# A change to a kernel

A Trainium2 kernel in raw Bass. Each change is traced through the code before it is run; then its result is given, and at the end why.

## The inputs

From the reference program:

~~~python
D_MODEL = 1024
BATCH = 1
SEQ = 256
DEPTH = 1
N_META = 16
GDN_HEADS = 8
GDN_DK = 128
GDN_DV = 128
CONV_WIDTH = 4
CHUNK = 64
ATT_HEADS = 8
ATT_KV_HEADS = 2
ATT_HD = 128
ATT_GROUP = ATT_HEADS // ATT_KV_HEADS
IDX_HEADS = 8
IDX_HD = 64
TOPK_MAX = 256
Q_BLOCK = 128
ROPE_THETA = 10000.0
D_FF = 4 * D_MODEL
EPS = 1e-6
GDN_QK_W = GDN_HEADS * GDN_DK
GDN_V_W = GDN_HEADS * GDN_DV
ATT_Q_W = ATT_HEADS * ATT_HD
ATT_KV_W = ATT_KV_HEADS * ATT_HD
SPLITS = (GDN_QK_W, GDN_QK_W, GDN_V_W, GDN_V_W, GDN_HEADS, GDN_HEADS,
          ATT_Q_W, ATT_KV_W, ATT_KV_W, IDX_HEADS * IDX_HD, IDX_HD, IDX_HEADS,
          D_MODEL, D_MODEL)
N_IN = sum(SPLITS)
DEPTH_2 = 2
HEAD_DIM = 64
MIX_HEADS = 12
MIX_WIDTH = MIX_HEADS * HEAD_DIM
MEM_HEADS = 4
MEM_WIDTH = MEM_HEADS * HEAD_DIM
MEM_LEN = 256
CONV_WIDTH_2 = 3
ROPE_DIM = HEAD_DIM // 4
ROPE_THETA_2 = 500000.0
MOBA_BLOCK = 256
MOBA_TOPK = 3
MOBA_Q_CHUNK = 16
D_FF_2 = 2816
N_EXPERTS = 8
TOP_K = 2
LN_EPS = 1e-5
def setup_inputs(seed=0):
    out = dict(first_inputs(seed))
    for name, value in second_inputs(seed + 1).items():
        if name != "x":
            out[name + "_2"] = value
    return out
def setup_inputs(seed=0):
    import zlib
    import numpy as np
    out = dict(_drawn_inputs(seed))
    spreads = {}
    factors = {'post_mlp_norm': 2.806}
    for name, (base, spread) in spreads.items():
        noise = np.random.default_rng([zlib.crc32(name.encode()), seed]).standard_normal(out[name].shape)
        drawn = base * np.exp(spread * noise) if base else spread * noise
        out[name] = jnp.asarray(drawn.astype(out[name].dtype))
    for name, factor in factors.items():
        out[name] = (out[name] * factor).astype(out[name].dtype)
    return out
~~~

## The kernel

This version passes the check below. Parts that the changes do not touch are left out, as marked.

~~~python
from contextlib import ExitStack
import numpy as np
import concourse.bass as bass
from concourse import mybir
F32 = mybir.dt.float32
F32R = mybir.dt.float32r
I32 = mybir.dt.int32
U32 = mybir.dt.uint32
ALU = mybir.AluOpType
ACT = mybir.ActivationFunctionType
AX = mybir.AxisListType.X
P = 128
NM = 16
SEQ = 256
T = NM + SEQ
NRAW, NHI = 6, 4
BLK = 2048
NBIG = 8
RNG = NRAW * BLK + 2 * 8 * T
ARN = 26472
NEG = -1e30
TAKEN = -3e38
C_IN = dict(gq=0, gk=1024, gv=2048, gz=3072, gb=4096, ga=4104, aq=4112, ak=5136, av=5392,
            iq=5648, ik=6160, iw=6224, gate_a=6232, gate_b=7256)
def shape_constants():
# ... lines 26 to 43 left out
    for name, dim in (("A", 128), ("I", 64)):
        inv = f(10000.0) ** (-np.arange(0, dim, 2, dtype=f) / f(dim))
        ang = pos[None, :] * inv.astype(f)[i % (dim // 2)][:, None]
        out["cos" + name] = np.cos(ang).astype(f)
        out["sin" + name] = np.where(s % dim < dim // 2, -np.sin(ang), np.sin(ang)).astype(f)
# ... lines 49 to 107 left out
        self.turn, self.held, self.at, self.kept = 0, {}, {}, []
# ... lines 109 to 118 left out
        self.at[key] = b
# ... lines 120 to 127 left out
class Pair:
    def __init__(self, hi, lo):
        self.hi, self.lo = hi, lo
class Weights:
    def __init__(self, tag):
        self.tag, self.blocks, self.at, self.slot, self.before = tag, [], {}, [], []
    def add(self, name, parts, shape):
        self.at[name] = len(self.blocks)
# ... lines 136 to 143 left out
def program(nc, A, cst, out):
    off, ncst = layout()
    ctx = ExitStack()
    with ctx:
        sems = {}
        def sem(name):
            if name not in sems:
                sems[name] = ctx.enter_context(nc.semaphore(name))
            return sems[name]
        def sb(name, shape, dt=F32):
            return ctx.enter_context(nc.sbuf_tensor(name, shape, dt))
        arena = sb("arena", [P, ARN])
        ring = sb("ring", [P, RNG])
        ring_r = nc.alloc_sbuf_tensor_at("ring_r", [P, RNG], F32R, offset=nc.lookup_mloc("ring").addr)
        arena_r = nc.alloc_sbuf_tensor_at("arena_r", [P, ARN], F32R, offset=nc.lookup_mloc("arena").addr)
        hi_ring = sb("hi_ring", [P, NHI * BLK], F32R)
        C = sb("consts", [P, ncst])
        vec = sb("vec", [P, 224])
        sm = sb("sm", [P, 512])
        posi = sb("posi", [P, SEQ], I32)
        ix = sb("ix", [P, 2, 8], U32)
        flag = sb("flag", [P, 1], I32)
        bank = [ctx.enter_context(nc.psum_tensor(f"bank{i}", [P, 512], F32)) for i in range(8)]
        counts = Counts()
        plays, banks = emit(A, cst, out, sem, counts, off, arena, arena_r, ring, ring_r, hi_ring, C, vec, sm, posi, ix, flag, bank)
        idle = Idle()
        for play in plays:
            play(idle)
        counts.rewind()
        for b in banks:
            b.rewind()
        pe, dve, act, pool, sp = plays
        block = ctx.enter_context(nc.Block())
        @block.tensor
        def _(e):
            pe(e)
        @block.vector
        def _(e):
            dve(e)
        @block.scalar
        def _(e):
            act(e)
        @block.gpsimd
        def _(e):
            pool(e)
        @block.sync
        def _(e):
            sp(e)
def emit(A, cst, out, sem, counts, off, arena, arena_r, ring, ring_r, hi_ring, C, vec, sm, posi, ix, flag, bank):
    def cc(name, a=0, b=None):
        o, n = off[name]
        return C[:, o + a:o + (n if b is None else b)]
    def shaped(a, dims):
        if len(dims) == 2:
            return a.rearrange("p (a b) -> p a b", a=dims[0])
        if len(dims) == 3:
            return a.rearrange("p (a b c) -> p a b c", a=dims[0], b=dims[1])
        return a
    def at(o, *dims, of=arena):
        n = int(np.prod(dims))
        assert o + n <= ARN, o + n
        return shaped(of[:, o:o + n], dims)
    def pair_at(o, *dims):
        n = int(np.prod(dims))
        return Pair(at(o, *dims, of=arena_r), at(o + n, *dims, of=arena_r))
    def flat(a):
        return a.rearrange("p a b -> p (a b)")
    def bc(ap, n):
        return ap.unsqueeze(1).to_broadcast([P, n, P])
    smtop = [0]
    def small(n):
        a = sm[:, smtop[0]:smtop[0] + n]
        smtop[0] += n
        assert smtop[0] <= 512
# ... lines 218 to 224 stand in the diff
    def whole(v):
        return v
    W, WO = Weights("w"), Weights("o")
    win = A["w_in"][0]
    def weigh(name, w, c0, ncols):
        for g in range(ncols // 256):
            W.add((name, g), [(whole, source(w, 0, 8, c0 + 256 * g, 256))], (8, 256))
    def weigh_rows(name, w, KT):
        for hf in range(2):
            for k0 in range(0, KT, 4):
                nk = min(4, KT - k0)
                W.add((name, hf, k0), [(whole, source(w, k0, nk, 512 * hf, 512))], (nk, 512))
    UPS = [(512 * j, 512, 4) for j in range(5)] + [(2560, 256, 8)]
    def weigh_experts(of):
        for x in range(8):
            up, down = A["w_gu_moe_2"][0, x], A["w_down_moe_2"][0, x]
            for j, (c0, n, nk) in enumerate(UPS):
                for side in range(2):
                    for k0 in range(0, 8, nk):
                        of.add(("up", x, j, side, k0), [(whole, source(up, k0, nk, 2816 * side + c0, n))], (nk, n))
            for f in range(0, 22, 2):
                of.add(("down", x, f), [(whole, down[f * P:(f + 2) * P, :].rearrange("(k p) n -> p k n", p=P))], (2, 1024))
    for name in ("gk", "gq", "gv", "gz"):
        weigh(name, win, C_IN[name], 1024)
    W.blocks[0] = ([(lambda v, h=h: v[:, 4 * h:4 * h + 4, :], source(win, 4 * h, 4, C_IN["gk"], 256)) for h in range(2)], (8, 256))
    weigh("iq", win, C_IN["iq"], 512)
    W.add(("ik", 0), [(lambda v: v[:, :, 0:64], source(win, 0, 8, C_IN["ik"], 64)),
                      (lambda v: v[:, :, 64:128], source(win, 0, 8, C_IN["ik"], 64))], (8, P))
    weigh("ak", win, C_IN["ak"], 256)
    weigh("av", win, C_IN["av"], 256)
    for name in ("aq", "gate_a", "gate_b"):
        weigh(name, win, C_IN[name], 1024)
    weigh("wa", A["w_branch_gdn"][0], 0, 1024)
    weigh("wb", A["w_branch_dsa"][0], 0, 1024)
    weigh_rows("wo", A["w_out"][0], 8)
    weigh(("mk", 0), A["w_mem_kv_2"][0], 0, 256)
    weigh(("mv", 0), A["w_mem_kv_2"][0], 256, 256)
    weigh("mlp_up", A["w_up"][0], 0, 4096)
    weigh_rows("mlp_dn", A["w_down"][0], 32)
    weigh("uc", A["w_in_a_2"][0], 768, 768)
    weigh("uh", A["w_in_a_2"][0], 1536, 768)
    weigh(("qm", 0), A["w_in_a_2"][0], 2304, 256)
    weigh("ub", A["w_in_a_2"][0], 0, 768)
    weigh_rows(("o", 0), A["w_o_2"][0], 8)
    for j in range(11):
        W.add(("dg", j), [(whole, source(A["w_gu_dense_2"][0], 0, 8, 256 * j, 256))], (8, 256))
        W.add(("du", j), [(whole, source(A["w_gu_dense_2"][0], 0, 8, 2816 + 256 * j, 256))], (8, 256))
    weigh_rows("dd", A["w_down_dense_2"][0], 22)
    weigh("kx", A["w_kv_shared_2"], 0, 768)
    weigh("vx", A["w_kv_shared_2"], 768, 768)
    weigh("qx", A["w_q_b_2"][0], 0, 768)
    weigh(("qm", 1), A["w_q_b_2"][0], 768, 256)
    weigh_rows(("o", 1), A["w_o_2"][1], 8)
    first_expert = len(W.blocks)
    weigh_experts(W)
    weigh_experts(WO)
    W.place(first_expert, NRAW, [NRAW, NRAW + 1] + [(first_expert + j) % NRAW for j in range(NRAW)])
    WO.place(0, NRAW, list(range(NBIG)))
    def halves(i, of):
        k, n = of.blocks[i][1]
        a, b = of.slot[i] * BLK, (i % NHI) * BLK
        return Pair(shaped(hi_ring[:, b:b + k * n], (k, n)), shaped(ring_r[:, a:a + k * n], (k, n)))
    def sp_blocks(q, of):
        for i, (parts, (k, n)) in enumerate(of.blocks):
            a = of.slot[i] * BLK
            slot = shaped(ring[:, a:a + k * n], (k, n))
            if of.before[i] is not None:
                q.wait_ge(("used", of.tag, of.before[i]))
            elif of.slot[i] >= NRAW and of is W:
                q.wait_ge(("end", "tokens", "pe"))
            if i == 0 and of is W:
                for h, (pick, src) in enumerate(parts):
# ... lines 297 to 302 left out
    def act_high(q, upto, of=None):
        of = of or W
        for i in range(q.cast.get(of.tag, 0), min(upto, len(of.blocks) - 1) + 1):
            m = int(np.prod(of.blocks[i][1]))
            a, b = of.slot[i] * BLK, (i % NHI) * BLK
# ... lines 308 to 312 left out
    POOL_LOW = [W.at["aq", 2], W.at["aq", 3], W.at["gate_a", 0]]
    def dve_low(q, upto, of=None):
        of = of or W
        for i in range(q.cast.get(of.tag, 0), min(upto, len(of.blocks) - 1) + 1):
            m = int(np.prod(of.blocks[i][1]))
            a, b = of.slot[i] * BLK, (i % NHI) * BLK
# ... lines 319 to 322 left out
            q.e.tensor_tensor(ring_r[:, a:a + m], ring[:, a:a + m], hi_ring[:, b:b + m].bitcast(F32), ALU.subtract).then_inc(*q.did(("lo", of.tag, i)))
    def pool_low(q, i):
        m = int(np.prod(W.blocks[i][1]))
        a, b = W.slot[i] * BLK, (i % NHI) * BLK
        q.wait_ge(("hi", W.tag, i))
        q.e.tensor_tensor(ring_r[:, a:a + m], ring[:, a:a + m], hi_ring[:, b:b + m].bitcast(F32), ALU.subtract).then_inc(*q.did(("lo", W.tag, i)))
# ... lines 329 to 342 left out
                t = mm3(q, ps[:, 0:n], (w.hi[:, k, m * P:(m + 1) * P], w.lo[:, k, m * P:(m + 1) * P]),
                        (x.hi[:, k, x0:x0 + n], x.lo[:, k, x0:x0 + n]), k == 0, k == 7)
            t.then_inc(*q.did(("ps", tile, j), *([("used", W.tag, i)] if m == many - 1 else [])))
            yield j
    def pe_linear(q, name, g, tile, x, x0, n, ready, after=None):
        for j in pe_tiles(q, name, g, tile, x, x0, n, ready):
            if after is not None:
                after(j)
    def pe_opening(q, parts, x, x0, n, ready):
        tiles = []
        for name, g, tile in parts:
            i = W.at[name, g]
            w = halves(i, W)
            q.wait_ge(("lo", W.tag, i))
            for m in range(2):
                tiles.append((B.take(q, tile, 2 * g + m), w, m, [("ps", tile, 2 * g + m)] + ([("used", W.tag, i)] if m else [])))
        for k in range(8):
            q.wait_ge(*ready(k))
            for ps, w, m, ends in tiles:
                t = mm3(q, ps[:, 0:n], (w.hi[:, k, m * P:(m + 1) * P], w.lo[:, k, m * P:(m + 1) * P]),
                        (x.hi[:, k, x0:x0 + n], x.lo[:, k, x0:x0 + n]), k == 0, k == 7)
                if k == 7:
                    t.then_inc(*q.did(*ends))
    def pe_tokens(q, name, g, tile, x, ready, c):
        i = W.at[name, g]
        w = halves(i, W)
        q.wait_ge(("lo", W.tag, i))
        ps = B.take(q, tile, 2 * g + c)
        for k in range(8):
            q.wait_ge(*ready(k))
            t = mm3(q, ps[:, 0:256], (x.hi[:, k, c * P:(c + 1) * P], x.lo[:, k, c * P:(c + 1) * P]), (w.hi[:, k, :], w.lo[:, k, :]), k == 0, k == 7)
        t.then_inc(*q.did(("ps", tile, 2 * g + c), *([("used", W.tag, i)] if c else [])))
    def act_root_ahead(q):
        q.e.activation(idle1, one1, ACT.Sqrt).then_inc(*q.did())
    def dve_split(q, hi, lo, src, event, *done):
        q.wait_ge(event)
        q.e.tensor_tensor(lo, src, hi.bitcast(F32), ALU.subtract).then_inc(*q.did(*done))
    def act_split(q, hi, src, event, *done):
        q.wait_ge(event)
        q.e.copy(hi, src).then_inc(*q.did(*done))
    xin, min_, rows = at(0, 2, 1024), at(2048, 1024)[0:NM, :], at(3072, 2, P)
    squares, ss, ss1 = [at(3328 + 1024 * j, 1024) for j in range(3)], small(3), small(2)
    wr = shaped(small(64), (8, 8))
    dtb, alog = small(8), small(8)
    eps6, eps5, one1, idle1, neg1 = small(1), small(1), small(1), small(1), small(1)
    bwr = shaped(sm[:, smtop[0]:smtop[0] + 64], (8, 8))
    aT, g3, b3, iw = small(24), small(24), small(24), small(16)
    na, ea = small(24), small(24)
    gG, gB, GC, GL = small(17), small(17), small(17), small(17)
    eg, ekt, egl, nbe = small(17), small(17), small(17), small(17)
    gmb, hm = small(16), small(16)
    vrows, nvec = {"conv_w": 128}, 0
    for key, n in VECTORS:
        vrows[key] = nvec
        nvec += n
    def vcol(name, i):
        return vec[:, vrows[name] + i:vrows[name] + i + 1]
    gq, gk, gv = at(0, 8, T), at(2176, 8, T), at(4352, 8, T)
    D, DT = at(2176, 17, P), at(4352, 17, P)
    dec, AT, nkb, kta, vb = [at(6528 + 2176 * j, 17, P) for j in range(5)]
    S1, S2 = at(17408, 8, P), at(18432, 8, P)
    MTs, Ys = [at(23400 + 512 * j, 4, P) for j in range(3)], [at(24936 + 512 * j, 4, P) for j in range(3)]
    metaMT, metaY = at(23040, P), at(23168, P)
    blocks, first_blocks = at(19456, 16, 16), at(19712, 16, 16)
    turnedU, turnedZ, zprod = at(19712, 512), at(20224, 256), at(2176, 256)
    zrows, zblocks, ident16 = at(2432, 256), at(3712, 16, 16), small(16)
    ebs = [S1[:, 0:4, :], S1[:, 4:8, :], S2[:, 2:6, :], at(22528, 4, P)]
    kmeta, vmeta = S2[:, 0, :], S2[:, 1, :]
    smallT = at(23040, T)
    wsm, wsmall = at(6400, 8, 24), pair_at(6592, 8, 24)
    l2sq = [at(19456 + SEQ * j, SEQ) for j in range(8)]
    metasq = at(21504, P)
    rk, gBr, qs, rh = small(17), small(17), small(16), small(16)
# ... lines 416 to 426 stand in the diff
    swapped = {("ik",): at(15168, T)}
    swapped |= {("iq", j): at(14080 + T * j, SEQ) for j in range(4)}
    swapped |= {("ak", j): at(13056 + T * j, T) for j in range(2)}
# ... lines 430 to 442 stand in the diff
    yT = at(10752, 8, SEQ)
    late, later = off["Us"][0], off["cosA"][0]
# ... lines 445 to 464 stand in the diff
    ixf, sel, ge, posm, cnt = at(8272, 2, 8), at(8288, 2, 8), at(8304, 2, 8), at(8320, 2, 8), at(8336, 8)
    lgT = at(8344, SEQ)
    pm = at(8600, 2, 2 * P, of=arena_r)
    gs = at(9112, 8)
    ST = [at(9624 + 256 * j, SEQ, of=arena_r) for j in range(4)]
    xs2 = pair_at(10648, 8, 2 * P)
    hh, hp = at(14744, 2816), pair_at(17560, 22, P)
    acc, moe_gains = at(2048, 2, 1024), at(0, 2, 1024)
    lparts, lmv, linv = at(9128, 24), at(9152, 4), at(9156, 2)
    wsum, wbias, shift = small(8), small(8), small(2)
    ye = pair_at(0, 1024)
    fin, last_gb, last_sq = at(13824, 2, 1024), at(10648, 2, 1024), at(4096, 1024)
    vx4 = vx.rearrange("p a (h d) -> p a h d", d=65)
    alpha = float(4 ** 0.25)
    def sp_first(q):
        q.e.dma_start(C[:, 0:2 * P], cst[:, 0:2 * P]).then_inc(*q.landed("in_ident", ("in", "ident")))
        q.e.dma_start(min_, A["meta_tokens"]).then_inc(*q.landed("in_meta", ("in", "meta")))
        for a in range(2):
            q.e.dma_start(xin[:, a, :], A["x"][0, a * P:(a + 1) * P, :]).then_inc(*q.landed(f"in_x{a}", ("in", "x", a)))
        q.e.dma_start(rows[0:nvec, 0, :], A["vectors"][0:nvec, :]).then_inc(*q.landed("in_vec"))
        q.e.dma_start(rows[0:96, 1, :], A["vectors"][nvec:nvec + 96, :]).then_inc(*q.landed("in_vec", ("in", "vec")))
        q.e.dma_start(wsm, A["gate_weights"].rearrange("p (k n) -> p k n", n=24)).then_inc(*q.landed("in_small", ("in", "small")))
    def sp_smalls(q):
        q.e.dma_start(dtb, A["dt_bias"].to_broadcast([P, 8])).then_inc(*q.landed("in_gate"))
        q.e.dma_start(alog, A["a_log"].to_broadcast([P, 8])).then_inc(*q.landed("in_gate", ("in", "gate")))
        q.e.dma_start(posi[:, :], A["positions_2"].to_broadcast([P, SEQ])).then_inc(*q.landed("in_pos", ("in", "pos")))
        q.e.dma_start(wr, A["w_router_2"][0].rearrange("(k p) n -> p k n", p=P)).then_inc(*q.landed("in_router", ("in", "router")))
    def sp_consts(q):
        q.e.dma_start(C[:, 2 * P:], cst[:, 2 * P:]).then_inc(*q.landed("in_const", ("in", "const")))
    def first_half(h, of):
        return of[:, 1024 * h:1024 * h + 1024]
    def pe_turn_token(q, k):
        q.wait_ge(("unit", 0), ("unit", 1), ("unit", 2))
        hT = B.take(q, "hT", k)
        q.e.transpose(hT[:, 0:NM], min_[:, k * P:(k + 1) * P], cc("ident")[0:NM, 0:NM])
        q.e.transpose(hT[:, NM:NM + P], xin[:, 0, k * P:(k + 1) * P], ident)
        q.e.transpose(hT[:, NM + P:T], xin[:, 1, k * P:(k + 1) * P], ident).then_inc(*q.did(("ps", "hT", k)))
    def pe_stir(q, name, n):
        ps = B.take(q, "stir", name)
        for _ in range(n):
            q.e.matmul(ps[:, 0:P], ident, ident, start=True, stop=True).then_inc(*q.did())
    def pe_load(q):
        q.wait_ge(("in", "ident"))
        pe_stir(q, 0, 10)
        for j, n in ((0, nvec), (1, 96)):
            q.wait_ge(("in", "vec"))
            ps = B.take(q, "rows", j)
            q.e.transpose(ps[:, 0:n], rows[0:n, j, :], cc("ident")[0:n, 0:n]).then_inc(*q.did(("ps", "rows", j)))
        pe_stir(q, 1, 9)
        for k in range(6):
            pe_turn_token(q, k)
        w = halves(0, W)
        tiles = [B.take(q, "gk", m) for m in range(2)]
        for k in range(8):
            q.wait_ge(("lo", "half", k // 4), ("x", "n", k))
            for m in range(2):
                t = mm3(q, tiles[m][:, 0:T], (w.hi[:, k, m * P:(m + 1) * P], w.lo[:, k, m * P:(m + 1) * P]), (nX.hi[:, k, :], nX.lo[:, k, :]), k == 0, k == 7)
                if k == 7:
                    t.then_inc(*q.did(("ps", "gk", m), *([("used", W.tag, 0)] if m else [])))
            if k < 2:
                pe_turn_token(q, k + 6)
        ps = B.take(q, "small", 0)
        q.wait_ge(("lo", "small"))
        for k in range(8):
            t = mm3(q, ps[0:24, 0:T], (wsmall.hi[:, k, :], wsmall.lo[:, k, :]), (nX.hi[:, k, :], nX.lo[:, k, :]), k == 0, k == 7)
        t.then_inc(*q.did(("ps", "small")))
        q.mark("load")
    def act_load(q):
        q.wait_ge(("eps",))
        act_root_ahead(q)
        for a, x in ((2, min_), (0, xin[:, 0, :])):
            n = x.shape[0]
            q.wait_ge(("in", "x", 0) if a == 0 else ("in", "meta"))
            q.e.activation(squares[a][0:n, :], x, ACT.Square, accum_out=ss[0:n, a:a + 1]).then_inc(*q.did(("sums", a)))
        q.wait_ge(("in", "x", 1))
        q.e.activation(squares[1][:, 0:512], xin[:, 1, 0:512], ACT.Square, accum_out=ss1[:, 0:1]).then_inc(*q.did(("half", "sums")))
# ... lines 541 to 548 left out
        for k in range(8):
            q.wait_ge(("ps", "hT", k), ("vec", 0))
            q.e.activation(nX.hi[:, k, :], B("hT", k)[:, 0:T], ACT.Copy, scale=vcol("pre_mix_norm", k)).then_inc(*q.did(("xhi", "n", k)))
# ... lines 552 to 556 left out
    def dve_load(q):
# ... lines 558 to 572 left out
        q.e.tensor_tensor(first_half(0, ring_r), first_half(0, ring), first_half(0, hi_ring).bitcast(F32), ALU.subtract).then_inc(*q.did(("lo", "half", 0)))
        q.cast[W.tag] = 1
        for k in range(8):
            q.wait_ge(("xhi", "n", k))
            q.e.scalar_tensor_tensor(out=nX.lo[:, k, :], in0=B("hT", k)[:, 0:T], scalar=vcol("pre_mix_norm", k), in1=nX.hi[:, k, :].bitcast(F32), op0=ALU.mult, op1=ALU.subtract).then_inc(*q.did(("x", "n", k)))
# ... lines 578 to 580 left out
                q.e.tensor_tensor(wsmall.lo, wsm, wsmall.hi.bitcast(F32), ALU.subtract).then_inc(*q.did(("lo", "small")))
        dve_low(q, 1)
        q.mark("load")
    def pool_load(q):
# ... lines 585 to 588 left out
        q.e.tensor_tensor(first_half(1, ring_r), first_half(1, ring), first_half(1, hi_ring).bitcast(F32), ALU.subtract).then_inc(*q.did(("lo", "half", 1)))
# ... lines 590 to 637 left out
            q.e.tensor_tensor(aT[0:n, 8 * c:8 * c + 8], ps[0:n, 8:16], dtb[0:n, :], ALU.add).then_inc(*q.did(("at", c)))
# ... lines 639 to 847 left out
    def pe_delta_in(q):
        for i in range(1, 4):
            for j in pe_tiles(q, "gk", i, "gk", nX, 0, T, xn):
# ... lines 851 to 856 left out
        for i in range(4):
            for j in pe_tiles(q, "gq", i, "gq", nX, 0, T, xn):
# ... lines 859 to 877 left out
        for i in range(4):
            pe_linear(q, "gv", i, "gv", nX, 0, T, xn)
# ... lines 880 to 997 left out
    def dve_substitute(q, i):
# ... lines 999 to 1001 left out
        prod = shaped(zprod[:, 0:2 * (8 - c0) * n], (2, 8 - c0, n))
# ... lines 1003 to 1072 left out
    def pe_base(q):
        for r in range(4):
            for j in pe_tiles(q, "gz", r, "gz", nX, NM, SEQ, xn):
# ... lines 1076 to 1195 left out
    AQ = [(("aq", j), aq[:, j, :]) for j in range(8)]
# ... lines 1197 to 1199 left out
    def pe_scan(q):
# ... lines 1201 to 1213 left out
        for c in range(2):
            for hp in range(0, 8, 4):
# ... lines 1216 to 1225 left out
                pe_linear(q, name, r, name, nX, x0, n, xn)
# ... lines 1227 to 1336 left out
    def act_heads_split(q, r):
        act_split(q, flat(yg.hi[:, 2 * r:2 * r + 2, :]), flat(oT[:, 2 * r:2 * r + 2, :]), ("onorm", r), ("yghi", r))
    def dve_heads_split(q, r):
        two = slice(2 * r, 2 * r + 2)
        dve_split(q, flat(yg.hi[:, two, :]), flat(yg.lo[:, two, :]), flat(oT[:, two, :]), ("yghi", r), ("yg", r))
# ... lines 1342 to 1370 left out
    def sp_swap_queries(q, r):
        q.wait_ge(("end", "scan", "pe"))
        for j in (2 * r, 2 * r + 1):
            sp_swap(q, f"aq{j}", [("aq", j)], aq[:, j, :], swapped["aq", j], 128, 64, ("raw", "aq", j))
# ... lines 1375 to 1393 left out
    def pe_index_in(q):
        for j in pe_tiles(q, "av", 0, "av", nX, 0, T, xn):
# ... lines 1396 to 1399 left out
        for r in range(4):
            for j in pe_tiles(q, "aq", r, "aq", nX, NM, SEQ, xn):
# ... lines 1402 to 1419 left out
    def act_index_in(q):
# ... lines 1421 to 1430 left out
        act_high(q, W.at["aq", 0] + 2)
        act_raw(q, "aq", 0, aq[:, 0, :], QN)
        act_scores(q, 12, 16)
        act_heads_root(q)
        act_raw(q, "aq", 1, aq[:, 1, :], QN)
        for r in range(1, 4):
            if r == 2:
                act_heads_rows(q)
            act_high(q, W.at["aq", r] + 2)
            for j in (2 * r, 2 * r + 1):
                act_raw(q, "aq", j, aq[:, j, :], QN)
# ... lines 1442 to 1475 left out
    def dve_index_in(q):
# ... lines 1477 to 1481 left out
        dve_ropes(q, [(("aq", 0), aq[:, 0, :], cc("sinA", NM))])
        dve_ropes(q, [(("aq", j), aq[:, j, :], cc("sinA", NM)) for j in range(1, 4)])
        q.mark("index")
    def dve_ropes_between(q):
        for a in (4, 6):
            for j in (a, a + 1):
                dve_rope_sin(q, ("aq", j), cc("sinA", NM))
            for j in (a, a + 1):
                dve_rope_add(q, ("aq", j), aq[:, j, :])
            yield
    def pool_index_in(q):
# ... lines 1493 to 1501 left out
        pool_rope(q, ("aq", 0), aq[:, 0, :], cc("cosA", NM))
        pool_low(q, POOL_LOW[2])
        for j in range(1, 4):
            pool_rope(q, ("aq", j), aq[:, j, :], cc("cosA", NM))
        for j in range(4, 8):
            pool_rope(q, ("aq", j), aq[:, j, :], cc("cosA", NM))
# ... lines 1508 to 1584 left out
    def dve_attention(q, H, filler=iter(())):
        nm, N = H.name, len(H.items)
        for i in range(N + 6):
            if 0 <= i - 5 < N and H.get(i - 5)[1]:
                u, o = H.get(i - 5)[0], (i - 5) // 2
                q.wait_ge(("ohi", nm, o), *([("yg", (o - 1) // 2)] if o else []))
# ... lines 1591 to 1614 left out
    dsa = Heads("dsa", [dict(q=aq[:, h, :], k=ak[:, h // 4, :], v=lambda j, h=h: av[:, j, (h // 4) * P:(h // 4 + 1) * P],
                             bias=lambda qt: mb[:, qt, 0:NM + P * (qt + 1)], nk=lambda qt: NM + P * (qt + 1), hd=P, p0=0,
                             out=(yd.hi[:, h, :], yd.lo[:, h, :]), t=[("roped", "aq", h), ("roped", "ak", h // 4), ("av", 2)]) for h in range(8)],
# ... lines 1618 to 1620 left out
    def pe_branch_gates(q):
        for name, dst in GATED:
            for r in range(4):
                yield from pe_tiles(q, name, r, name, nX, NM, SEQ, xn)
# ... lines 1625 to 1658 left out
    def pe_merge(q):
        for r in range(4):
            pe_linear(q, "wa", r, "wa", yg, 0, SEQ, lambda k: [("yg", k // 2)])
        for r in range(4):
            pe_linear(q, "wb", r, "wb", yd, 0, SEQ, lambda k: [("out", "dsa", k)])
        q.mark("merge")
    def act_merge(q):
# ... lines 1666 to 1668 left out
        for r in range(4):
            act_high(q, W.at["wb", r] + 2)
            for j in (2 * r, 2 * r + 1):
                if j == 0:
                    q.wait_all("dsa")
                act_split(q, mg.hi[:, j, :], gate_b[:, j, :], ("merged", j), ("mghi", j))
        q.mark("merge")
    def dve_merge(q):
# ... lines 1677 to 1682 left out
        for r in range(4):
            dve_low(q, W.at["wb", r] + 2)
            for j in (2 * r, 2 * r + 1):
# ... lines 1686 to 1690 left out
                if j:
                    dve_split(q, mg.hi[:, j - 1, :], mg.lo[:, j - 1, :], gate_b[:, j - 1, :], ("mghi", j - 1), ("mg", j - 1))
        dve_split(q, mg.hi[:, 7, :], mg.lo[:, 7, :], gate_b[:, 7, :], ("mghi", 7), ("mg", 7))
# ... lines 1694 to 1696 left out
    def sp_x_again(q):
        q.wait_all("dsa")
        q.e.dma_start(xin2, A["x"][0].rearrange("(a p) d -> p a d", p=P)).then_inc(*q.landed("in_x2", ("in", "x2")))
# ... lines 1700 to 1708 left out
    def sp_memory(q):
        q.wait_ge(("ps", "wa", 7))
        q.e.dma_start(memin, A["mem_2"][0].rearrange("(a p) d -> p a d", p=P)).then_inc(*q.landed("in_mem", ("in", "mem")))
# ... lines 1712 to 1718 left out
    def memT_ready(k):
        return [("memT", k - k % 2)]
# ... lines 1721 to 1729 left out
    def pe_later_keys(q, m, ks):
# ... lines 1731 to 1733 left out
        for k in ks:
            t = mm3(q, ps[:, 0:SEQ], (w.hi[:, k, :], w.lo[:, k, :]), (memT.hi[:, k, :], memT.lo[:, k, :]), k == 0, k == 7)
# ... lines 1736 to 1741 left out
    def act_later_values(q):
        q.wait_ge(("used", W.tag, W.at["dd", 1, 4]))
        for h in range(2):
            q.wait_ge(("in", "mv", h))
            q.e.copy(flat(mv_later[h].hi), flat(mv_raw[h])).then_inc(*q.did(("hi", "mv", h)))
    def dve_later_values(q):
        for h in range(2):
            dve_split(q, flat(mv_later[h].hi), flat(mv_later[h].lo), flat(mv_raw[h]), ("hi", "mv", h), ("lo", "mv", h))
    def pe_later_values(q, c, ks):
        ps = B.take(q, ("mv", 1), c) if ks[0] == 0 else B(("mv", 1), c)
        q.wait_ge(("lo", "mv", 0), ("lo", "mv", 1))
        for k in ks:
            w, x = mv_later[k // 4], slice(c * P, (c + 1) * P)
            t = mm3(q, ps[:, 0:SEQ], (memT.hi[:, k, x], memT.lo[:, k, x]), (w.hi[:, k % 4, :], w.lo[:, k % 4, :]), k == 0, k == 7)
# ... lines 1756 to 1826 left out
    def act_weighed(q, ln, bufs, ks):
        for k in ks:
            act_split(q, X.hi[:, k, :], bufs[k % 4], ("q", ln, k), ("xhi", ln, k))
    def dve_weighed(q, ln, bufs, ks, gain, offset=None):
        for k in list(ks) + [ks[-1] + 1]:
# ... lines 1832 to 1841 left out
            if k - 1 in ks:
                q.wait_ge(("q", ln, k - 1))
                dve_split(q, X.hi[:, k - 1, :], X.lo[:, k - 1, :], bufs[(k - 1) % 4], ("xhi", ln, k - 1), ("x", ln, k - 1))
# ... lines 1845 to 1872 left out
    def pe_mix(q):
        for key, k0 in pe_rows(q, "wo", 8, "wo", mg, lambda k: [("mg", k)]):
            if key == (0, 1) and k0 == 4:
                q.wait_ge(("in", "mem"))
                pe_turned(q, "memT", memin)
        pe_linear(q, ("mk", 0), 0, ("mk", 0), memT, 0, SEQ, memT_ready)
        pe_tokens(q, ("mv", 0), 0, ("mv", 0), memT, memT_ready, 0)
        pe_norm(q, "x2", n2)
        pe_tokens(q, ("mv", 0), 0, ("mv", 0), memT, memT_ready, 1)
        q.mark("mix")
    def act_mix(q):
        for hf, k0, nk in row_blocks("wo", 8):
# ... lines 1885 to 1887 left out
            if (hf, k0) == (1, 0):
                for k in range(0, 8, 2):
                    act_split(q, flat(memT.hi[:, k:k + 2, :]), B("memT", k), ("ps", "memT", k), ("memThi", k))
# ... lines 1891 to 1909 left out
    def dve_mix(q):
        for hf, k0, nk in row_blocks("wo", 8):
# ... lines 1912 to 1914 left out
            if (hf, k0) == (1, 0):
                for k in range(0, 8, 2):
                    dve_split(q, flat(memT.hi[:, k:k + 2, :]), flat(memT.lo[:, k:k + 2, :]), B("memT", k), ("memThi", k), ("memT", k))
                    B.drop(("memT", k), ("memT", k))
            if k0 == 4:
                for c in range(2):
                    for r in (2 * hf, 2 * hf + 1):
                        dve_row_gains(q, "wo", r, c, mix, mix_gain)
                    if hf:
                        q.wait_ge(("in", "x2"))
                        dve_rows_normed(q, "wo", c, mix, mix_sq, r_mix, xin2, ("x2",))
# ... lines 1926 to 1944 left out
    def pe_mlp(q):
        pe_opening(q, [("mlp_up", r, "mlp_up") for r in range(2)], X, 0, SEQ, lambda k: [("x", "x2", k)])
        for r in range(2, 16):
            pe_linear(q, "mlp_up", r, "mlp_up", X, 0, SEQ, lambda k: [("x", "x2", k)])
        finish(pe_rows(q, "mlp_dn", 32, "mlp_dn", u_, lambda k: [("u", k)]))
# ... lines 1950 to 1952 left out
    def act_mlp(q):
        for r in range(16):
# ... lines 1955 to 1957 left out
            for j in (2 * r, 2 * r + 1):
# ... lines 1959 to 1961 left out
                q.e.activation(ut[j % 4], B("mlp_up", j)[:, 0:SEQ], ACT.Relu).then_inc(*q.did(("relu", j)))
                B.drop(("mlp_up", j), ("relu", j))
                if j:
                    act_split(q, u_.hi[:, j - 1, :], ut[(j - 1) % 4], ("usq", j - 1), ("uhi", j - 1))
        act_split(q, u_.hi[:, 31, :], ut[31 % 4], ("usq", 31), ("uhi", 31))
        for hf, k0, nk in row_blocks("mlp_dn", 32):
# ... lines 1968 to 1970 left out
            if (hf, k0) == (1, 0):
                q.wait_ge(("angle",))
                q.e.activation(sin2, ang, ACT.Sin).then_inc(*q.did(("sin2",)))
                q.e.activation(kf, ang, ACT.Sin, scale=0.5).then_inc(*q.did(("sinhalf",)))
            if k0 == 28:
                if hf:
                    act_root_ahead(q)
                for c in range(2):
                    for r in (2 * hf, 2 * hf + 1):
                        act_row_squares(q, "mlp_dn", r, c, dn_junk, dn_sq)
                    if hf:
                        act_row_root(q, "mlp_dn", c, r_dn)
        for k in range(0, 8, 2):
            act_split(q, X.hi[:, k:k + 2, :], B("turned", "x3", k).rearrange("p (a t) -> p a t", a=2), ("ps", "turned", "x3", k), ("xhi", "x3", k))
        act_memory(q, 1, (0,))
        q.mark("mlp")
    def dve_mlp(q):
        for r in range(16):
            dve_low(q, W.at["mlp_up", r] + 2)
            for j in (2 * r, 2 * r + 1):
                q.wait_ge(("relu", j))
                q.e.tensor_tensor(ut[j % 4], ut[j % 4], ut[j % 4], ALU.mult).then_inc(*q.did(("usq", j)))
                if j:
                    dve_split(q, u_.hi[:, j - 1, :], u_.lo[:, j - 1, :], ut[(j - 1) % 4], ("uhi", j - 1), ("u", j - 1))
        dve_split(q, u_.hi[:, 31, :], u_.lo[:, 31, :], ut[31 % 4], ("uhi", 31), ("u", 31))
        for hf, k0, nk in row_blocks("mlp_dn", 32):
# ... lines 1997 to 2001 left out
            if (hf, k0) == (1, 12):
                q.wait_ge(("sinhalf",))
                q.e.tensor_tensor(kf, kf, kf, ALU.mult).then_inc(*q.did(("halfsq",)))
                q.wait_ge(("halfsq",))
                q.e.tensor_scalar(cos2, kf, -2.0, 1.0, ALU.mult, ALU.add).then_inc(*q.did(("cos2",)))
            if k0 == 28:
                for c in range(2):
                    for r in (2 * hf, 2 * hf + 1):
                        dve_row_gains(q, "mlp_dn", r, c, dn, dn_gain)
                    if hf:
                        dve_rows_normed(q, "mlp_dn", c, dn, dn_sq, r_dn, xr, ("z", "x3"))
        for k in range(0, 8, 2):
            dve_split(q, X.hi[:, k:k + 2, :], X.lo[:, k:k + 2, :], B("turned", "x3", k).rearrange("p (a t) -> p a t", a=2), ("xhi", "x3", k), ("x", "x3", k))
# ... lines 2015 to 2018 left out
    def dve_angles(q):
        two_pi, n = 2 * np.pi, [0]
        def step():
            n[0] += 1
            return q.did(("ang", n[0]), ("angle",))
        q.wait_ge(("in", "pos"), ("u", 31))
        q.e.tensor_copy(ang, posi[:, :]).then_inc(*step())
        q.wait_ge(("ang", n[0]))
        q.e.tensor_scalar(ang, ang, cc("inv2"), None, ALU.mult).then_inc(*step())
        for big in (4096.0, 1.0):
# ... lines 2029 to 2035 left out
            q.wait_ge(("ang", n[0]))
            q.e.tensor_scalar(kf, ang, float(1.0 / (two_pi * big)), None, ALU.mult).then_inc(*step())
            q.wait_ge(("ang", n[0]))
            q.e.tensor_copy(posi[:, :], kf).then_inc(*step())
            q.wait_ge(("ang", n[0]))
            q.e.tensor_copy(kf, posi[:, :]).then_inc(*step())
            for part in parts:
                q.wait_ge(("ang", n[0]))
                q.e.scalar_tensor_tensor(out=ang, in0=kf, scalar=-part, in1=ang, op0=ALU.mult, op1=ALU.add).then_inc(*step())
        for cmp_, sgn in ((ALU.is_gt, -two_pi), (ALU.is_lt, two_pi)):
            q.wait_ge(("ang", n[0]))
            q.e.tensor_scalar(kf, ang, float(np.pi) if sgn < 0 else -float(np.pi), float(sgn), cmp_, ALU.mult).then_inc(*step())
            q.wait_ge(("ang", n[0]))
            q.e.tensor_tensor(ang, ang, kf, ALU.add).then_inc(*step())
        q.wait_ge(("ang", n[0]))
        q.e.tensor_scalar(ang, ang, 3.1415925, -3.1415925, ALU.min, ALU.max).then_inc(*step())
# ... lines 2052 to 2152 left out
    def act_pairs(q, H):
        nm, N = H.name, len(H.items)
        for i in range(N + 8):
# ... lines 2156 to 2172 left out
            if 0 <= i - 7 < N and (i - 7) % 2:
                u, qt = H.get(i - 7)[0:2]
                n, k = (i - 7) // 2, u["k2"]
                act_split(q, mix2.hi[:, k:k + 2, qt * P:(qt + 1) * P], B(nm, "ot", n)[:, 0:SEQ].rearrange("p (e t) -> p e t", e=2), ("ps", nm, "ot", n), ("ohi", nm, n))
            yield
    def dve_pairs(q, H):
        nm, N = H.name, len(H.items)
        for i in range(N + 9):
# ... lines 2181 to 2203 left out
            if 0 <= i - 8 < N and (i - 8) % 2:
                u, qt = H.get(i - 8)[0:2]
                n, k, part = (i - 8) // 2, u["k2"], slice(qt * P, (qt + 1) * P)
                dve_split(q, mix2.hi[:, k:k + 2, part], mix2.lo[:, k:k + 2, part], B(nm, "ot", n)[:, 0:SEQ].rearrange("p (e t) -> p e t", e=2), ("ohi", nm, n), ("mix2", nm, k, qt))
                B.drop((nm, "ot", n), ("mix2", nm, k, qt))
# ... lines 2209 to 2215 left out
    def paired(nm, k):
        return [("mix2", nm, k - k % 2, qt) for qt in range(2)]
# ... lines 2218 to 2223 left out
    def pe_layer0(q):
        pe_opening(q, [("uc", r, "uc") for r in range(2)], X, 0, SEQ, x3)
        pe_linear(q, "uc", 2, "uc", X, 0, SEQ, x3)
        for r in range(3):
            pe_linear(q, "uh", r, "uh", X, 0, SEQ, x3)
        pe_linear(q, ("qm", 0), 0, ("qm", 0), X, 0, SEQ, x3)
        pairs = pe_pairs(q, mem0)
        for r in range(3):
            pe_linear(q, "ub", r, "ub", X, 0, SEQ, x3, lambda j: advance(pairs, 2))
        finish(pe_rows(q, ("o", 0), 8, "o0", mix2, lambda k: [("mix2", k)] if k < 6 else paired("mem0", k)))
# ... lines 2234 to 2238 left out
    def act_layer0(q):
# ... lines 2240 to 2250 left out
        for r in range(3):
            act_high(q, W.at["ub", r] + 2)
            for j in (2 * r, 2 * r + 1):
                act_split(q, mix2.hi[:, j, :], uc[:, j, :], ("ub", j), ("mix2hi", j))
# ... lines 2255 to 2263 left out
    def dve_layer0(q):
# ... lines 2265 to 2282 left out
        for r in range(3):
            dve_low(q, W.at["ub", r] + 2)
            for j in (2 * r, 2 * r + 1):
# ... lines 2286 to 2288 left out
                if j:
                    dve_split(q, mix2.hi[:, j - 1, :], mix2.lo[:, j - 1, :], uc[:, j - 1, :], ("mix2hi", j - 1), ("mix2", j - 1))
                advance(pairs, 2)
        dve_split(q, mix2.hi[:, 5, :], mix2.lo[:, 5, :], uc[:, 5, :], ("mix2hi", 5), ("mix2", 5))
# ... lines 2293 to 2305 left out
    def pe_dense(q):
        pe_opening(q, [("dg", 0, "dg"), ("du", 0, "du")], X, 0, SEQ, lambda k: [("x", "a0", k)])
        for j in range(1, 11):
            pe_linear(q, "dg", j, "dg", X, 0, SEQ, lambda k: [("x", "a0", k)])
            pe_linear(q, "du", j, "du", X, 0, SEQ, lambda k: [("x", "a0", k)])
        finish(pe_rows(q, "dd", 22, "dd", gg, lambda k: [("gg", k)]))
# ... lines 2312 to 2315 left out
    def act_dense(q):
        for j in range(11):
# ... lines 2318 to 2320 left out
            for f in (2 * j, 2 * j + 1):
                q.wait_ge(("ps", "dg", f))
                if f >= 4:
                    q.wait_ge(("gg", f - 4))
# ... lines 2325 to 2327 left out
            for f in (2 * j, 2 * j + 1):
                act_split(q, gg.hi[:, f, :], gtmp[f % 4], ("gu", f), ("gghi", f))
# ... lines 2330 to 2336 left out
    def dve_dense(q):
        rest = dve_both_weighed(q, "a0")
        for j in range(11):
            dve_low(q, W.at["dg", j] + 2)
            dve_low(q, W.at["du", j] + 2)
            for f in (2 * j, 2 * j + 1):
# ... lines 2343 to 2345 left out
                if f:
                    dve_split(q, gg.hi[:, f - 1, :], gg.lo[:, f - 1, :], gtmp[(f - 1) % 4], ("gghi", f - 1), ("gg", f - 1))
            if j >= 2:
                next(rest, None)
        dve_split(q, gg.hi[:, 21, :], gg.lo[:, 21, :], gtmp[21 % 4], ("gghi", 21), ("gg", 21))
# ... lines 2351 to 2368 left out
    def pe_layer1(q):
        pe_opening(q, [("kx", r, "kx") for r in range(2)], X, 0, SEQ, xb0)
        pe_linear(q, "kx", 2, "kx", X, 0, SEQ, xb0)
        for r in range(3):
            for c in range(2):
                pe_tokens(q, "vx", r, "vx", X, xb0, c)
        for r in range(3):
            pe_linear(q, "qx", r, "qx", X, 0, SEQ, xb0)
        pe_linear(q, ("qm", 1), 0, ("qm", 1), X, 0, SEQ, xb0)
# ... lines 2378 to 2383 left out
        rows = pe_rows(q, ("o", 1), 8, "o1", mix2, lambda k: paired("moba", k), lambda c: lambda k: [("mix2", "moba", k - k % 2, c)])
# ... lines 2385 to 2424 left out
    def act_raw_turned(q, ks, cs):
# ... lines 2426 to 2429 left out
        q.e.copy(yT[:, ks[0]:ks[-1] + 1, a:b], shaped(B(*key)[:, 0:n], (len(ks), b - a))).then_inc(*q.did(*[("vT", k, c) for k in ks for c in cs]))
# ... lines 2431 to 2562 left out
    def dve_top_two(q, c):
# ... lines 2564 to 2574 left out
        q.e.tensor_copy(ixf[:, c, :], ix[:, c, :]).then_inc(*q.did(("ixf", c)))
        q.wait_ge(("ixf", c))
        for r in range(2):
            q.e.tensor_scalar(oh[:, c, r, :], cc("iota8"), ixf[:, c, r:r + 1], None, ALU.is_equal).then_inc(*q.did(("oh", c)))
        q.wait_ge(("oh", c))
        q.e.tensor_tensor(sel[:, c, :], oh[:, c, 0, :], oh[:, c, 1, :], ALU.add).then_inc(*q.did(("sel", c)))
    def pe_place(q, c):
        ps = B.take(q, "place", c)
        q.wait_ge(("sel", c))
        t = q.e.matmul(ps[:, 0:8], cc("U"), sel[:, c, :], start=True, stop=(c == 0))
        if c == 1:
            t = q.e.matmul(ps[:, 0:8], ones, sel[:, 0, :], start=False, stop=True)
        t.then_inc(*q.did(("ps", "place", c)))
    def dve_place(q, c):
        q.wait_ge(("ps", "place", c))
        q.e.tensor_tensor(posm[:, c, :], B("place", c)[:, 0:8], sel[:, c, :], ALU.mult).then_inc(*q.did(("place", c)))
# ... lines 2591 to 2604 left out
    def pe_router(q):
        pe_stir(q, "sel", 6)
        pe_place(q, 1)
        ps = B.take(q, "count")
        q.e.matmul(ps[:, 0:8], ones, sel[:, 0, :], start=True, stop=False)
        q.e.matmul(ps[:, 0:8], ones, sel[:, 1, :], start=False, stop=True).then_inc(*q.did(("ps", "count")))
# ... lines 2611 to 2615 left out
    def dve_router(q):
# ... lines 2617 to 2623 left out
        q.e.tensor_reduce(cnt[:, 0:1], B("count")[:, 0:8], AX, ALU.max).then_inc(*q.did(("most",)))
        B.drop(("count",), ("most",))
    def dve_gates(q):
# ... lines 2627 to 2634 left out
        for c in range(2):
# ... lines 2636 to 2638 left out
            q.e.tensor_scalar(ge[:, c, :], oh[:, c, 0, :], g_[:, 0:1], None, ALU.mult).then_inc(*q.did(("ge0", c)))
        for c in range(2):
            g_ = gt2[:, c, :]
            q.wait_ge(("ge0", c), ("g1", c))
            q.e.scalar_tensor_tensor(out=ge[:, c, :], in0=oh[:, c, 1, :], scalar=g_[:, 1:2], in1=ge[:, c, :], op0=ALU.mult, op1=ALU.add).then_inc(*q.did(("ge", c)))
        q.wait_ge(("most",))
        q.e.tensor_scalar(cnt[:, 1:2], cnt[:, 0:1], float(P), None, ALU.is_gt).then_inc(*q.did(("over",)))
        q.wait_ge(("over",))
        q.e.tensor_copy(flag[:, :], cnt[:, 1:2]).then_inc(*q.did(("flag",)))
# ... lines 2648 to 2705 left out
    def pe_pick_places(q, R, x):
        pf = pm.bitcast(F32)
        q.wait_ge(("ge", 0), ("ge", 1))
        for y in range(2):
# ... lines 2710 to 2712 left out
            for c in range(2):
                t = q.e.matmul(ps[:, SEQ:SEQ + 1], pf[:, c, P * y:P * y + P], ge[:, c, x + y:x + y + 1], start=(c == 0), stop=(c == 1))
            t.then_inc(*q.did(("ps", R.tag, "st", x + y), ("pmused", R.tag, x)))
    def dve_pick_ones(q, R, x, y, cs):
        if x:
            q.wait_ge(("pmused", R.tag, x - 2))
        for c in cs:
            q.wait_ge(("place", c))
            q.e.tensor_scalar(pm[:, c, P * y:P * y + P], cc("iota", R.base + 1, R.base + P + 1), posm[:, c, x + y:x + y + 1], None, ALU.is_equal).then_inc(*q.did(("pm", R.tag, x)))
# ... lines 2722 to 3160 left out
    def sp(e):
        q = Engine(e, "sp", counts, sem)
        sp_first(q)
        for i in sp_blocks(q, W):
            if i == 2:
                sp_smalls(q)
            elif i == NRAW - 1:
                sp_consts(q)
            elif i == W.at["ik", 0] + NRAW - 1:
                sp_swap_index(q)
            elif i == W.at["ak", 0] + NRAW - 1:
                sp_swap_keys(q)
            elif i in range(W.at["aq", 0] + NRAW - 1, W.at["aq", 3] + NRAW):
                if i == W.at["aq", 0] + NRAW:
                    sp_heads_rows(q)
                sp_swap_queries(q, i - W.at["aq", 0] - NRAW + 1)
            elif i == W.at["gate_b", 3] + NRAW:
                sp_x_again(q)
            elif i == W.at["wa", 3] + NRAW:
                sp_memory(q)
            elif i == W.at["mlp_up", 2] + NRAW:
                q.wait_ge(("end", "mix", "pe"))
                sp_gain(q, "mlp_dn", "post_mlp_norm", dn_gain)
            elif i == W.at["mlp_dn", 1, 28]:
                sp_later_keys(q, 0, ("used", W.tag, W.at["mlp_dn", 1, 4]))
            elif i == W.at["ub", 2] + NRAW:
                sp_later_keys(q, 1, ("mix2", 5))
            elif i == W.at["uc", 0] + NRAW:
                sp_gains(q, "a0", ("ln1_g_2", "ln1_b_2"), 0, ("end", "mlp", "act"), ("end", "mlp", "dve"))
            elif i == W.at["dg", 6] + NRAW:
                sp_gains(q, "b0", ("ln2_g_2", "ln2_b_2"), 0, ("y", "a0", 0), ("y", "a0", 1))
                sp_later_values(q, *[("end", "layer0", other) for other in ("pe", "act", "dve")])
            elif i in range(W.at["kx", 0] + NRAW - 1, W.at["kx", 2] + NRAW):
                r = i - W.at["kx", 0] - NRAW + 1
                sp_swap_two(q, "kx", kx, r, ("kx", 2 * r), ("kx", 2 * r + 1))
            elif i in range(W.at["qx", 0] + NRAW - 1, W.at["qx", 2] + NRAW):
                r = i - W.at["qx", 0] - NRAW + 1
# ... lines 3198 to 3233 left out
~~~

## The check

Each version is built for the chip and then run in the instruction-level simulator with its race detector on. The run must end, and the outputs must be finite and agree with the reference within bounds. A version can fail by a data race, a semaphore race, a deadlock, NaN or inf, wrong values, a read of memory that it has not written, or a refusal by the build. The simulator fills memory that was never written with NaN and refuses most reads of bytes that still belong to an earlier tile.

## Change 1, to the kernel above

~~~diff
--- before.py
+++ after.py
@@ -218,7 +218,7 @@
         return a
     B = Banks([b[:, :] for b in bank])
     nX = Pair(*[shaped(ring_r[:, NRAW * BLK + 8 * T * j:NRAW * BLK + 8 * T * (j + 1)], (8, T)) for j in range(2)])
-    X = Pair(nX.hi[:, :, 0:SEQ], nX.lo[:, :, 0:SEQ])
+    X = Pair(*[shaped(ring_r[:, o:o + 8 * SEQ], (8, SEQ)) for o in (NRAW * BLK + 16, NRAW * BLK + 16 + 8 * SEQ)])
     ident, ones = cc("ident"), cc("ones")
     def source(w, k0, nk, c0, gw):
         return w[k0 * P:(k0 + nk) * P, c0:c0 + gw].rearrange("(k p) n -> p k n", p=P)
@@ -416,11 +416,11 @@
     oT = at(10880, 8, SEQ)
     gz = at(20480, 8, SEQ)
     wT, vn, ktm = AT, D, AT[:, 0:8, :]
-    yg = pair_at(2176, 8, SEQ)
+    yg = pair_at(2168, 8, SEQ)
     rhT, hn = at(6272, P)[0:16, :], [at(o, 512) for o in (13056, 13568, 14080, 16768)]
     sq2 = [flat(AT[:, 2 * j:2 * j + 2, :]) for j in range(8)]
-    aq = at(6528, 8, SEQ)
-    yd = pair_at(8576, 8, SEQ)
+    aq = at(6520, 8, SEQ)
+    yd = pair_at(8568, 8, SEQ)
     iq, ik, ak, av = at(19456, 4, SEQ), at(22528, T), at(22800, 2, T), at(14896, 3, 256)
     avraw = at(13056, 2, T)
     mb, m8, work = at(15664, 2, T), at(16208, 2, 8), at(16224, 2, T)
@@ -430,13 +430,13 @@
     swapped |= {("aq", j): at(SEQ * j, SEQ) for j in range(8)}
     rel = [at(17584 + T * j, T) for j in range(3)]
     gate_a, gate_b = at(20656, 8, SEQ), at(0, 8, SEQ)
-    mg, xin2 = pair_at(13056, 8, SEQ), at(17152, 2, 1024)
+    mg, xin2 = pair_at(13016, 8, SEQ), at(17152, 2, 1024)
     mix, n2, mix_gain = at(6528, 2, 1024), at(8576, 2, 1024), at(19200, 1024)
     mix_junk, x2_junk, qx2 = at(10624, 256), at(10880, 512), [at(11648 + SEQ * j, SEQ) for j in range(4)]
     mix_sq, x2_sq, r_mix, r_x2 = at(12672, 2, 4), at(12680, 2, 2), at(12684, 2), at(12686, 2)
-    u_, dn = pair_at(2048, 32, SEQ), at(18432, 2, 1024)
-    ut = [at(18432 + SEQ * j, SEQ) for j in range(4)]
-    dn_gain, dn_junk, dn_sq, r_dn = at(21248, 1024), at(20992, 256), at(22272, 2, 4), at(22280, 2)
+    u_, dn = pair_at(2072, 32, SEQ), at(18456, 2, 1024)
+    ut = [at(18456 + SEQ * j, SEQ) for j in range(4)]
+    dn_gain, dn_junk, dn_sq, r_dn = at(21272, 1024), at(21016, 256), at(22296, 2, 4), at(22304, 2)
     xr, xv = at(0, 2, 1024), at(2048, 2, 1024)
     gains, qt = at(4096, 2, 1024), [at(20000 + SEQ * j, SEQ) for j in range(4)]
     parts6, mv, rr = at(21104, 2, 24), at(21152, 2, 2), at(21156, 2)
@@ -445,20 +445,20 @@
     kms = [shaped(C[:, late + 512 * j:late + 512 * j + 512], (2, SEQ)) for j in range(2)]
     vms = [shaped(C[:, o:o + 520], (2, 4, 65)) for o in (late + 1024, later)]
     cos2, sin2 = C[:, later + 520:later + 776], C[:, later + 776:later + 1032]
-    mix2 = pair_at(6656, 8, SEQ)
+    mix2 = pair_at(6616, 8, SEQ)
     kx, vx = at(10752, 6, SEQ), at(12288, 2, 12 * 65)
-    memT, memin = pair_at(22376, 8, SEQ), at(2176, 2, 1024)
+    memT, memin = pair_at(22328, 8, SEQ), at(2176, 2, 1024)
     mk_raw = [at(2048, 8, P), at(14368, 8, P)]
     mk_later = [Pair(at(3072, 8, P, of=arena_r), at(2048, 8, P, of=arena_r)), Pair(at(15904, 8, P, of=arena_r), at(14368, 8, P, of=arena_r))]
     mv_raw = [at(18944, 4, SEQ), at(21304, 4, SEQ)]
-    mv_later = [Pair(at(6656 + 1024 * h, 4, SEQ, of=arena_r), at(o, 4, SEQ, of=arena_r)) for h, o in ((0, 18944), (1, 21304))]
-    ang, kf = at(20480, SEQ), at(20736, SEQ)
+    mv_later = [Pair(at(6616 + 1024 * h, 4, SEQ, of=arena_r), at(o, 4, SEQ, of=arena_r)) for h, o in ((0, 18944), (1, 21304))]
+    ang, kf = at(20504, SEQ), at(20760, SEQ)
     qm = at(13856, 2, SEQ)
     uc, zp = at(14368, 6, SEQ), at(15904, 6, SEQ + 2)
     qx = at(14368, 6, SEQ)
     swap2 = {"kx": at(22376, 6, SEQ), "qx": at(23912, 6, SEQ)}
     swapped |= {(name, j): swap2[name][:, j, :] for name in swap2 for j in range(6)}
-    gg = pair_at(6656, 22, SEQ)
+    gg = pair_at(6616, 22, SEQ)
     gtmp = [at(17920 + SEQ * j, SEQ) for j in range(4)]
     xt = [pair_at(4096 + 2048 * c, 1024) for c in range(2)]
     lg, m8b, gt2, oh = at(8192, 2, 8), at(8208, 2, 8), at(8224, 2, 8), at(8240, 2, 2, 8)
~~~

### Trace

1. The hunks, in order.
 - X: two strided views of nX become one packed pair in the ring tail.
 - yg: base 2176 to 2168. aq: 6528 to 6520. yd: 8576 to 8568.
 - mg: 13056 to 13016.
 - u_: 2048 to 2072. dn and ut: 18432 to 18456. dn_gain, dn_junk, dn_sq and r_dn: up 24.
 - mix2: 6656 to 6616. memT: 22376 to 22328. mv_later hi: 6656 to 6616. ang and kf: up 24. gg: 6656 to 6616.
 - No wait, increment, bank or instruction changes.

2. X. NRAW * BLK = 12288 and RNG = 12288 + 4352 = 16640. The hi part is 12304..14352 and the lo part 14352..16400, inside the ring. X.lo[0] (14352..14608) now straddles nX.hi[7] (14192..14464) and nX.lo[0]. Can any nX read still be open? The last nX readers are the gate_a and gate_b tiles on PE. pe_merge, pe_mix's "wo" rows and the turns of x2 stand behind them on PE, and the Trainium skill states that matmuls complete in program order. `("xhi", ln, k)` follows those turns, so the straddle is harmless.

3. X against itself. Slices for different k stay disjoint: hi[k] = 12304 + 256k and lo[k] = 14352 + 256k. Reuse from x2 to x3, a0 and b0 is per k, as it was. `X.hi[:, k:k + 2, :]` keeps shape (2, 256). Expert slots 6 and 7 cover 12288..16384; first use in W waits `("end", "tokens", "pe")`, which also covers PE's reads of the packed layout.

4. yg = 2168..6264. The new bytes are 2168..2176, the last 8 columns of gq[:, 7] (gq is 0..2176). Could yg.hi[0] be written while the scan reads head 7? `act_heads_split` waits `("onorm", r)`. `act_heads_root(q)` comes after act_raw of aq 0, whose PSUM comes from PE after pe_scan. The onorm producer is left out, but a norm needs that root. The swapped queries fill 0..2048 and gate_b fills 0..2048, both below 2168. rhT starts at 6272, above 6264.

5. aq = 6520..8568. The new bytes 6520..6528 are the tail of DT slot 16 (DT is 4352..6528). DT readers are left out. aq[:, 0] is evacuated only after PE has passed the scan, and DT belongs to the delta stage whose result the scan consumes. No printed line reads DT later. aq's end meets yd's start at 8568 exactly.

6. yd: hi 8568..10616, lo 10616..12664. lo[o] shares bytes with oT (10880 + 256h), and the guard is `*([("yg", (o - 1) // 2)] if o else [])`.
 - o = 0: 10616..10872, no oT bytes.
 - o = 1: 10872..11128, head 0 only, guarded by yg 0.
 - o = 4: 11640..11896, the last 8 columns of head 2 and most of head 3; both belong to yg 1, the event waited.
 - o = 3: 11384..11640, last 8 of head 1 plus head 2. It waits yg 1, while head 1 belongs to yg 0, posted earlier by the same engine.
 - o = 7: 12408..12664, heads 5 and 6; yg 3 covers 6 and yg 2 is earlier.
 hi[0] = 8568..8824 still touches the start of sq2[0], read before the root. The guard holds after the shift.

7. mg = 13016..17112, with xin2 at 17152. Bytes 13016..13056 lie above yd.lo (12664), oT (12928) and r_x2 (12688); nkb (to 13056) is from the delta stage. The first mg.hi write waits `q.wait_all("dsa")`, and lo follows mghi.

8. u_ = 2072 + 2 * 8192 = 18456, where ut and dn begin. ut[3] ends at 19480 and dn ends at 20504, where ang begins. ang is 20504..20760, kf 20760..21016, dn_junk 21016..21272, dn_gain 21272..22296, dn_sq 22296..22304, r_dn 22304..22306. memT begins at 22328. Apart from ut and dn, which share a base as before, these ranges do not overlap.
 xr is 0..2048, untouched by u_.

9. Early reuse inside u_: `sp_later_keys(q, 0, ("used", W.tag, W.at["mlp_dn", 1, 4]))` loads mk_raw[0] at 2048..3072, and mk_later hi takes 3072..4096. By then k = 0..7 are consumed in the second half, freeing 2072..4120. Before that load, bytes 2048..2072 are in nobody's live range during the MLP. Covered.
 n2 and memin lie under u_, but u(0) needs the X of x2, which PE turned from n2, after memin in pe_mix.

10. dn_gain's DMA waits `("end", "mix", "pe")`; gate_a (20656..22704) was consumed by the merge before "wo". memT.hi[0] = 22328..22584 overlaps gate_a[6..7]. PE turns memin only at key (0, 1), k0 == 4, after waiting mg 4..7, and mg(7) is split from the finished gate_b. Closed for any gate_a reader that feeds that merge.

11. memT ends at 22328 + 4096 = 26424 ≤ 26472. mv_raw[1] = 21304..22328 touches its start without overlap. This mattered because the values land while memT is still needed by pe_later_values. The swap2 buffers at 22376 belong to layer 1, after those reads on PE.

12. gg: 6616 + 11264 = 17880, below gtmp at 17920. mv_later hi spans 6616..8664, and act_later_values waits `("used", W.tag, W.at["dd", 1, 4])`, which frees gg.hi[0..7] = 6616..8664, an exact fit. gg.lo[8] = 14296..14552 is the first to meet mk_raw[1]'s 14368, and index 8 also met it at the old base (14336..14592). gg.lo[6] = 13784..14040 is the first to meet qm at 13856; the old base gave 13824..14080, index 6 too.

13. mix2: hi 6616..8664, lo 8664..10712. Below it gains ends at 6144, and xt[0] ends at 6144; above it kx and yT start at 10752. Router scratch does alias it: sel[:, 0, :] at 8288..8296 was in hi[6] columns 96..104 and is now in columns 136..144, which are second-half tokens. Could the top-two of half 0 run while PE reads half 1 of mix2 for ("o", 1)? Router values come from PE products of turned rows. If all row blocks precede them on PE, the order holds; the interleaving in pe_layer1 after `rows = pe_rows(...)` is left out. lparts at 9128 was in lo[1] columns 168 onward and is now at 208 onward, second-half tokens either way.

14. Legality: every base remains a whole fp32 element and all DMA and engine partitions are unchanged, so no alignment rule of the Trainium skill is touched. `at` asserts stay below ARN.

15. Weighing: every edge that a buffer shares with an early-reuse guard (yd.lo with oT, gg.hi with mv_later, u_ with mk_raw) was moved consistently or has slack. The riskiest new access is the router scratch in mix2.hi[6], resting on PE order that is partly unseen, with aq over DT's last columns next. For the tightest visible case, yd.lo over oT, the `("yg", (o - 1) // 2)` wait closes it. No fault is shown; the forecast is a pass, with a race as the remaining risk.

Verdict before the run: it passes the check (chance of passing: 83 in 100).

### Result

The version failed with a data race.

~~~text
RaceCondition: Single-core race (core 0)
WRITE(arena) without proper synchronization with prior op READ(arena_r_50) which is PE instruction #6986, but this WRITE is only synchronized with PE instructions through #6976.
Prior Instruction I-7616 :  PE Matmult out=[dt.float32@bank6_set:[[512, 128], [1, 256]]] in=[dt.float32r@ring_r_49_set+5376:[[16640, 128], [1, 256]], dt.float32r@arena_r_50_set+8280:[[26472, 128], [1, 128]]] start_tensor_calc=False stop_tensor_calc=False tile_size=(128, 128) tile_position=(0, 0) 
Current Instruction I-18029 : DVE TensorTensor wait:S[dve_layer1]>=148 out=[dt.float32@arena_set+8288:[[26472, 128], [1, 8]]] in=[dt.float32@arena_set+8240:[[26472, 128], [1, 8]], dt.float32@arena_set+8248:[[26472, 128], [1, 8]]] op=AluOpType.add  update:S[dve_layer1]++1
~~~

## Trying a fix

Step 13 names the alias but leaves the order open. The message's current line is the DVE add writing `sel[:, 0, :]`, 8288..8296, from `oh`. Its prior line is a PE matmul reading 8280..8408. With `mix2 = pair_at(6616, 8, SEQ)`, that is `mix2.hi[6]`, 8152 + 128, the second token half. PE is covered only through #6976, while the read is #6986, so half 0's top two does not wait for all of half 1's rows. At base 6656 half 0 of `hi[6]` is 8192..8320, which contains `lg` through `ge`. The repair must put half 0's scratch back over tokens already consumed. Restoring this base covers `sel` and `ge` together, where moving `sel` alone would leave `ge` shifted. `lparts` and `gs` lie over second-half columns at either base.

~~~diff
--- before.py
+++ after.py
@@ -446,5 +446,5 @@
     vms = [shaped(C[:, o:o + 520], (2, 4, 65)) for o in (late + 1024, later)]
     cos2, sin2 = C[:, later + 520:later + 776], C[:, later + 776:later + 1032]
-    mix2 = pair_at(6616, 8, SEQ)
+    mix2 = pair_at(6656, 8, SEQ)
     kx, vx = at(10752, 6, SEQ), at(12288, 2, 12 * 65)
     memT, memin = pair_at(22328, 8, SEQ), at(2176, 2, 1024)
~~~

`mix2` again ends at 10752, exactly where `kx` and `yT` start, and `sel[:, 0, :]` falls in columns 96..104 of `hi[6]`, first-half tokens. The other moves stay. The new risk is the 40-column offset from `mv_later`, whose second block starts at 7640 and now meets the tail of `mix2.hi[3]`; its reads likely precede layer 1's attention outputs. A second race that the first one hid remains possible, but a pass is likely. Chance of passing: 87 in 100.

The patched version passed the check.

The pass confirms that putting `mix2` back at 6656 cures this race by address, with no added wait; it was not run on a chip. It gives up one line of the change, the shift of `mix2`, and keeps the others. The try's "must" is too strong: a wait that puts the add after half 1's reads, or scratch in bytes that nothing still reads, would also remove this race. The run does not show which order protects `mv_later`, whose blocks are now offset from `mix2.hi`; the forecast's "its reads likely precede layer 1's attention outputs" is a guess at left-out lines.

## Why change 1 failed

The rule that decides is the message's: a write to bytes that another engine may still read needs an order after that read. The Trainium skill's architecture page also calls unsynchronised concurrent access a real hazard, so a chip could feed router values into the second half's projection (not run). Before the change the scratch word lay over first-half tokens, likely protected because the router result comes from PE after the half-0 rows.

The trace in hindsight. Step 13 asked the right question, then left it on "If all row blocks precede them on PE, the order holds". The printed lines do not give that premise, and the message shows that the add is not ordered after a half-1 row matmul.

The printed code pointed the other way. `lambda c: lambda k: [("mix2", "moba", k - k % 2, c)]` gives the first row blocks a readiness per token half, and `dve_top_two(q, c)` works per half. Losing a half-based separation with no wait in its place should have been the finding.

Step 13 also says that below `mix2` "xt[0] ends at 6144". That omits `xt[1]`, at 6144..8192, which overlaps `mix2.hi`; no run blames it, and it still does so in the patched version.

Step 15 names this access as riskiest but says every edge shared with an early-reuse guard "was moved consistently or has slack", and then offers the `yd.lo` guard as the closing line. That wait says nothing about `sel`.

To carry over. When a buffer's base moves and scratch aliased onto it does not, recompute which slice and token half each scratch word hits. If it now falls in a slice or half that may still be read, find an order that puts the write after that read, either a wait or an order already implied by one; otherwise add one or keep the addresses apart.
